# A change to a kernel

A Trainium2 kernel in raw Bass. Each change is traced through the code before it is run; then its result is given, and at the end why.

## The inputs

From the reference program:

~~~python
D_MODEL = 1024
BATCH = 1
SEQ = 512
DEPTH = 1
GRID_W = 64
CTX_LEN = 256
D_MIX = D_MODEL
RET_DIM = 64
RET_WIDTH = D_MIX // 2
RET_HEADS = RET_WIDTH // RET_DIM
RWKV_DIM = 64
RWKV_WIDTH = D_MIX - RET_WIDTH
RWKV_HEADS = RWKV_WIDTH // RWKV_DIM
DECAY_LORA = 64
ICLR_LORA = 64
GATE_LORA = 128
CHUNK = 128
CONV_W = 3
N_EXPERTS = 16
EC_CAPACITY = 2
D_EXPERT = D_MODEL
ROPE_BASE = 10000.0
NORM_EPS = 1e-6
RWKV_GN_EPS = 64e-5
RET_COLS = 5 * RET_WIDTH
RWKV_SPLITS = (RWKV_WIDTH, RWKV_WIDTH, RWKV_WIDTH, DECAY_LORA, DECAY_LORA, ICLR_LORA, GATE_LORA, GATE_LORA)
RWKV_COLS = sum(RWKV_SPLITS)
D_IN = RET_COLS + RWKV_COLS
DEPTH_2 = 2
N_MIXERS = 3
HEAD_DIM = 64
EPS = 1e-6
NEG_INF = -1e30
A_HEADS = D_MODEL // HEAD_DIM
A_WINDOWS = (128, 512, 2048)
A_DILATIONS = (1, 4, 16)
A_GROUPS = len(A_WINDOWS)
ROPE_THETA = 500000.0
ROPE_DIMS = HEAD_DIM // 4
B_CONV_WIDTH = 3
C_Q_HEADS = D_MODEL // HEAD_DIM
C_KV_HEADS = 4
C_THETA = 10000.0
Q_BLOCK = 128
D_FF = 4 * D_MODEL
def setup_inputs(seed=0):
    out = dict(first_inputs(seed))
    for name, value in second_inputs(seed + 1).items():
        if name != "x":
            out[name + "_2"] = value
    return out
def setup_inputs(seed=0):
    import zlib
    import numpy as np
    out = dict(_drawn_inputs(seed))
    spreads = {}
    factors = {'rwkv_lnx_b': 8.0,
     'norm1_2': 2.787,
     'a_q_gain_2': 8.0,
     'a_k_gain_2': 8.0,
     'norm2_2': 3.792}
    for name, (base, spread) in spreads.items():
        noise = np.random.default_rng([zlib.crc32(name.encode()), seed]).standard_normal(out[name].shape)
        drawn = base * np.exp(spread * noise) if base else spread * noise
        out[name] = __import__('jax').numpy.asarray(drawn.astype(out[name].dtype))
    for name, factor in factors.items():
        out[name] = (out[name] * factor).astype(out[name].dtype)
    return out
~~~

## The kernel

This version passes the check below. Parts that the changes do not touch are left out, as marked.

~~~python
from contextlib import ExitStack
import numpy as np
import concourse.bass as bass
from concourse import mybir
F32 = mybir.dt.float32
F32R = mybir.dt.float32r
U32 = mybir.dt.uint32
ALU = mybir.AluOpType
ACT = mybir.ActivationFunctionType
AX = mybir.AxisListType.X
P = 128
D = 1024
# ... lines 13 to 16 left out
NT = T // P
# ... lines 18 to 58 left out
        self.slot, self.before = [], []
# ... lines 60 to 1294 left out
        elif hp in (0, 3):
# ... lines 1296 to 2339 left out
N_GROUP = 6
PER_GROUP = 6 * NT
N_SLOT = N_GROUP * PER_GROUP
LAST_TURN = N_SLOT - 4
LAST_STARTS = [LAST_TURN + t for t in (1, 2, 4, 6)]
N_TIME = N_SLOT + 14
def dilated_units():
    units = []
    for n in range(N_GROUP):
        per = 2 if n % 3 == 0 else 1
        for u in range(4 * per):
            s = PER_GROUP * (n + 1) + 2 + 2 * u if n + 1 < N_GROUP else LAST_STARTS[u]
            units.append((n, u // per, u % per, s))
    return units
def dilated(nc, g, f, groups, acc, spill, tables, restore, moves, num, md, o_tok, o_hi, o_lo, others, ahead):
# ... lines 2355 to 2390 left out
    with ExitStack() as tmp, nc.Block() as block:
# ... lines 2392 to 2420 left out
        def _(pe):
            w = None
            tp_free, pv_free = None, None
            def project(m):
                nonlocal w
                part, r, j = m // NT // 2, m // NT % 2, m % NT
                n = m // PER_GROUP
# ... lines 2428 to 2431 left out
                if m >= N_SLOT:
# ... lines 2433 to 2458 left out
                for j in range(NT):
                    last = nc.tensor.transpose(tp[:, j], f.q[:, j, c], g.ident[:])
                last.then_inc(q_turned, 1)
                tp_free = (q_written, 4 * n + hp + 1)
                if pv_free:
                    pe.wait_ge(*pv_free)
                for j in range(NT):
                    last = nc.tensor.transpose(k_bank[:, j * P:(j + 1) * P], f.k[:, j, c], g.ident[:])
                last.then_inc(k_turned, 1)
                pv_free = (k_written, 4 * n + hp + 1)
            def score(u):
                n, hp, i, s = units[u]
                near = is_near(n)
                pe.wait_ge(q_written, 4 * n + hp + 1)
                pe.wait_ge(k_written, 4 * n + hp + 1)
                if u:
                    pe.wait_ge(masked, 2 * u)
                for i, j in enumerate(tiles(u)):
                    first = j * P if near else HALO + j * P
                    if not near:
                        pieces = [(j, j + 1)]
                    else:
                        pieces = [(j - 1, j + 1)] if j else [(NT - 1, NT), (0, 1)]
                    c = 0
                    for lo, hi in pieces:
                        for e in range(2):
                            d = slice(HD * e, HD * (e + 1))
                            last = nc.tensor.matmul(by_query(n, sc[e][:])[:, i, c:c + (hi - lo) * P], f.qT[d, hp, first:first + P],
                                                    f.kT[d, hp, lo * P:hi * P], start=True, stop=True)
                        c += (hi - lo) * P
                last.then_inc(scored, 1)
            def turn(u, e):
                nonlocal tp_free
                n = 2 * u + e
                pe.wait_ge(*tp_free)
                if u == len(units) - 4:
                    stay_busy(nc, g, tp[:, 0], (10, 14)[e])
                pe.wait_ge(exped, n + 1)
                for c in range(NT):
                    last = nc.tensor.transpose(tp[:, c], f.s[n % 4][:, c], g.ident[:])
                last.then_inc(turned, 1)
                tp_free = (copied, n + 1)
            def apply(u, e):
                nonlocal pv_free
                n, hp, i, s = units[u]
                near = is_near(n)
                pe.wait_ge(copied, 2 * u + e + 1)
                if i == 0:
                    pe.wait_ge(*pv_free)
                h = slice((2 * hp + e) * HD, (2 * hp + e + 1) * HD)
                n_key = 2 if near else 1
                for i, j in enumerate(tiles(u)):
                    for c in range(n_key):
                        last = nc.tensor.matmul(pv[:, e, j], f.pT[e][:, n_key * i + c], groups[n].v[:, (j + c - 1) % NT if near else j, h],
                                                start=(c == 0), stop=(c == n_key - 1))
                last.then_inc(applied, 1)
                if e and u + 1 == len(units) or e and units[u + 1][0:2] != (n, hp):
                    pv_free = (kept, 4 * n + hp + 1)
            def turn_out(c):
                nonlocal tp_free
                pe.wait_ge(*tp_free)
                if c == 0:
                    stay_busy(nc, g, tp[:, 0], 17)
                    pe.wait_ge(out_ready, 1)
                for j in range(NT):
                    last = nc.tensor.transpose(tp[:, j], o_tok[:, j, c * P:(c + 1) * P], g.ident[:])
                last.then_inc(o_turned, 1)
                tp_free = (o_lowered, c + 1)
            def turn_last(c):
                if c == 3:
                    pe.wait_ge(*tp_free)
                    stay_busy(nc, g, tp[:, 0], 10)
                pe.wait_ge(out_ready, 2 + c)
                if c < 2:
                    pe.wait_ge(masked, 2 * len(units))
                else:
                    pe.wait_ge(o_lowered, 4 + c - 1)
                for j in range(NT):
                    last = nc.tensor.transpose(sc[c % 2][:, j], o_tok[:, j, c * P:(c + 1) * P], g.ident[:])
                last.then_inc(o_turned, 1)
# ... lines 2539 to 2545 stand in the diff
                    if 0 <= t < 4:
                        turn_in(n, t)
                for u, (n, hp, i, s) in enumerate(units):
                    if m == s:
                        score(u)
                    if m == s + 3:
                        turn(u, 0)
                    if m == s + 4:
                        turn(u, 1)
                        apply(u, 0)
                    if m == s + 5:
                        apply(u, 1)
                if OUT_FIRST <= m < OUT_FIRST + 4:
                    turn_out(m - OUT_FIRST)
                if m - 7 in LAST_STARTS:
                    turn_last(LAST_STARTS.index(m - 7))
        @block.scalar
        def _(act):
            def empty(m):
                part, j = m // NT // 2, m % NT
                n = part // 3
                if part == 0 and j == 0:
                    act.wait_ge(spilled, 16)
                if n and j == 0:
                    if part % 3 == 0:
                        act.wait_ge(q_turned, 4 * n)
                    elif part % 3 == 1:
                        act.wait_ge(k_turned, 4 * n)
                    elif n >= 2:
                        act.wait_ge(applied, 2 * (group_units[n - 2][-1] + 1))
                if j + 1 < NT:
                    act.wait_ge(filled, (NT - 1) * part + j + 1)
                else:
                    act.wait_ge(st.used, p0 + m // NT + 1)
                if part % 3 < 2:
                    if j == 0 and part % 3:
                        act.wait_ge(normed, 4 * n + 2)
                    elif j == 0 and n == 3:
                        act.wait_ge(num_moved, moved)
                    elif j == 0 and n > 3:
                        act.wait_ge(out_ready, 1)
                    nc.scalar.activation(groups[n].sq[:, j], flat(acc[j][:]), ACT.Square).then_inc(sq_written, 1)
                nc.scalar.copy((f.q, f.k, groups[n].v)[part % 3][:, j, :], flat(acc[j][:])).then_inc(emptied, 1)
            def root(i):
                act.wait_ge(meaned, i + 1)
                nc.scalar.activation(f.rt[:, i % 2], f.ms[:, i % 2], ACT.Sqrt).then_inc(rooted, 1)
            def write_q(n, hp):
                act.wait_ge(q_turned, 4 * n + hp + 1)
                if is_near(n):
                    nc.scalar.copy(f.qT[:, hp, 0:HALO], flat(tp[:])[:, T - HALO:T])
                nc.scalar.copy(f.qT[:, hp, HALO:HALO + T], flat(tp[:])).then_inc(q_written, 1)
            def exps(u, e):
                n, hp, i, s = units[u]
                h = 2 * hp + e
                act.wait_ge(maxed, 2 * u + e + 1)
                for i, j in enumerate(tiles(u)):
                    x = by_query(n, f.s[(2 * u + e) % 4][:])[:, i]
                    last = nc.scalar.activation(x, x, ACT.Exp, bias=groups[n].md[:, j, 0, h:h + 1], accum_out=groups[n].md[:, j, 1, h:h + 1])
                last.then_inc(exped, 1)
            def copy(u, e):
                n = 2 * u + e
                act.wait_ge(turned, n + 1)
                if n >= 2:
                    act.wait_ge(applied, n - 1)
                nc.scalar.copy(f.pT[e][:], tp[:]).then_inc(copied, 1)
            def weigh(i, x):
                act.wait_ge(shifted, i + 1)
                nc.scalar.activation(x, x, ACT.Exp).then_inc(weighed, 1)
            def round_out(half, c):
                act.wait_ge(o_turned, 4 * half + c + 1)
                nc.scalar.copy(o_hi[half][:, c], flat((sc[c % 2] if half else tp)[:])).then_inc(o_rounded, 1)
            st.round_until(act, p0 + 2)
            for k in range(LEAD, KD):
                ahead.round(act, k)
            for m in range(N_TIME):
                for u, (n, hp, i, s) in enumerate(units):
                    if m == s + 4:
                        copy(u, 0)
                    if m == s + 5:
                        copy(u, 1)
                for n in range(N_GROUP):
                    t = m - (PER_GROUP * (n + 1) if n + 1 < N_GROUP else LAST_TURN)
                    if 0 <= t < 4:
                        write_q(n, t)
                if m and m <= N_SLOT and (m - 1) // NT % 2:
                    empty(m - 1)
                if m and m <= N_SLOT and m % NT == 0:
# ... lines 2633 to 2643 left out
                if m == PAIR_WEIGHTS:
# ... lines 2645 to 2648 left out
                if OUT_FIRST <= m < OUT_FIRST + 4:
                    round_out(0, m - OUT_FIRST)
# ... lines 2651 to 2656 left out
        def _(dve):
# ... lines 2658 to 2762 left out
                step.link(dve, V.tensor_tensor(wt[:, 0, :, h], top[:, :, h], low[:, 2, :, h], ALU.min))
                step.mark(V.tensor_tensor(wd[:, 0, :, h], wt[:, 0, :, h], top[:, :, h], ALU.subtract))
                V.tensor_tensor(wd[:, 1, :, h], wt[:, 0, :, h], low[:, 2, :, h], ALU.subtract).then_inc(shifted, 1)
                step.settle(dve)
            def last_weights(i):
                h = slice(4 * i, 4 * i + 4)
                dve.wait_ge(weighed, 3 + i)
                dve.wait_ge(exped, 2 * (group_units[5][2 * i + 1] + 1))
                step.mark(V.tensor_tensor(wt[:, 0, :, h], wd[:, 0, :, h], wt[:, 2, :, h], ALU.mult))
                step.mark(V.tensor_tensor(wt[:, 1, :, h], wd[:, 1, :, h], den[:, 2, :, h], ALU.mult))
                step.settle(dve)
                step.link(dve, V.tensor_tensor(wt[:, 0, :, h], wt[:, 0, :, h], wt[:, 1, :, h], ALU.add))
                step.link(dve, V.reciprocal(wt[:, 0, :, h], wt[:, 0, :, h]))
                step.link(dve, V.tensor_tensor(wd[:, 0:2, :, h], wd[:, 0:2, :, h], every(wt[:, 0, :, h], 2), ALU.mult))
                step.link(dve, V.tensor_tensor(num[:, 0, :, h], num[:, 0, :, h], wide(wd[:, 0, :, h]), ALU.mult))
            def keep_last(hp):
                h = slice(2 * hp, 2 * hp + 2)
                dve.wait_ge(applied, 2 * (group_units[5][hp] + 1))
                weights = wd[:, 1, :, h].rearrange("p j e -> p e j").unsqueeze(3).to_broadcast([P, 2, NT, HD])
                V.tensor_tensor(by_pair(num[:, 2, :, h]), pv[:], weights, ALU.mult).then_inc(kept, 1)
                dve.wait_ge(kept, 21 + hp)
                out = o_tok.rearrange("p j (h d) -> p j h d", d=HD)[:, :, h]
                V.tensor_tensor(out, num[:, 0, :, h], num[:, 2, :, h], ALU.add).then_inc(out_ready, 1)
            def reduce_out(half, c):
                dve.wait_ge(o_rounded, 4 * half + c + 1)
                V.tensor_tensor(o_lo[half][:, c], flat((sc[c % 2] if half else tp)[:]), o_hi[half][:, c].bitcast(F32),
                                ALU.subtract).then_inc(o_lowered, 1)
            for k in range(LEAD, KD):
                ahead.lower(dve, k)
            for m in range(N_TIME):
                for u, (n, hp, i, s) in enumerate(units):
                    if m == s + 6 and (u + 1 == len(units) or units[u + 1][0:2] != (n, hp)):
                        if n + 1 < N_GROUP:
                            keep(n, hp)
                        else:
                            keep_last(hp)
                    if m == s + 1:
                        maxima(u, 0)
                        maxima(u, 1)
                for n in range(N_GROUP):
                    t = m - (PER_GROUP * (n + 1) if n + 1 < N_GROUP else LAST_TURN)
                    if 0 <= t < 4:
                        write_k(n, t)
                for i in range(2 * N_GROUP):
                    if m == norm_slots(i)[0] - 1:
                        sum_squares(i, 0, NT - 1)
                    for slot, do in zip(norm_slots(i), (mean, scale, rotate)):
                        if m != slot:
                            continue
                        if i + 1 < 2 * N_GROUP or do is mean:
                            do(i)
                        elif do is scale:
                            scale(i, slice(0, GH // 2))
                            rotate(i, slice(0, GH // 2))
                        else:
                            scale(i, slice(GH // 2, GH))
                            rotate(i, slice(GH // 2, GH))
                if m == FIRST_WEIGHTS:
                    first_shift()
                if m == FIRST_WEIGHTS + 1:
                    first_weights()
                for i in range(3):
                    if m == FIRST_WEIGHTS + 2 + i:
                        weight(i)
                if m == FIRST_WEIGHTS + 6:
                    first_sum()
                if m == PAIR_WEIGHTS:
                    pair_shift()
                if m == PAIR_WEIGHTS + 1:
                    pair_weights()
                for i in range(3):
                    if m == PAIR_WEIGHTS + 1 + i:
                        pair_sum(i)
                for i in range(2):
                    if m == LAST_WEIGHTS[i]:
                        last_shift(i)
                    if m == LAST_WEIGHTS[i] + 1:
                        last_weights(i)
                if OUT_FIRST <= m < OUT_FIRST + 4:
                    reduce_out(0, m - OUT_FIRST)
                if m - 7 in LAST_STARTS:
# ... lines 2844 to 2850 stand in the diff
    return (first, first + 1, first + 2) if i == 2 * N_GROUP - 1 else (first, first + 2, first + 4)
def mlp_order():
    NP, quarters = D // PW, FF // D
    order = [(1, 0, n) for n in range(NP)]
    for q in range(quarters):
        if q + 1 < quarters:
            order.append((1, q + 1, 0))
        order += [(2, q, n) for n in range(NP)]
        if q + 1 < quarters:
            order += [(1, q + 1, n) for n in range(1, NP)]
    return order
def mlp(nc, g, nm, yT, x, banks, ahead, norm_of=None, store=None):
    sem, st = g.sem, g.stream
    p0 = st.taken
    NP = D // PW
    order = mlp_order()
    positive = sem(nm + "_relu_ready")
    squared = sem(nm + "_squared")
    rounded = sem(nm + "_rounded")
    hidden = sem(nm + "_hidden_ready")
    filled = sem(nm + "_filled")
    emptied = sem(nm + "_emptied")
    with ExitStack() as tmp, nc.Block() as block:
        hid = tmp.enter_context(nc.sbuf_tensor(nm + "_hid", [P, 2, KD, T], F32))
        hid_lo = g.twin(nm + "_hid_lo", [P, 2, KD, T], F32R)
        hid_hi = tmp.enter_context(nc.sbuf_tensor(nm + "_hid_hi", [P, 2, KD, T], F32R))
        hid_parts = (hid_hi[:], hid_lo[:])
        up, acc = [banks[0:2], banks[2:4]], banks[4:8]
        norm = norm_of(tmp, [b[:] for b in banks]) if norm_of else None
        added = sem(nm + "_tiles_added")
        @block.sync
        def _(sp):
            st.load_until(sp, p0 + len(order))
            if store:
                for j in range(NT):
                    sp.wait_ge(added, j + 1)
                    sp.dma_start(store[1][:, j], x[:, j]).then_inc(store[0], 16)
                sp.wait_ge(store[0], 16 * NT)
        @block.tensor
        def _(pe):
            for kind, q, n in order:
                i = NP * q + n
                w = st.take_split(pe)
                if kind == 1:
                    if i >= 2:
                        pe.wait_ge(squared, i - 1)
                    for h in range(2):
                        left, right = lambda a, k: w[a][:, k, h * P:(h + 1) * P], lambda b, k: yT[b][:, k, :]
                        if i + h == 0:
                            dense_behind(nc, up[0][0][:], left, right, lambda k: ahead.ready(pe, k))
                        else:
                            last = dense(nc, up[i % 2][h][:], left, right)
                else:
                    if n < 2:
                        pe.wait_ge(hidden, NP * q + NP // 2 * (n + 1))
                    for j in range(NT):
                        u = NT * (2 * q + n // 2) + j
                        if n % 2 == 0 and u >= NT:
                            pe.wait_ge(emptied, u - NT + 1)
                        last = dense_half(nc, acc[j][:], lambda a, k: hid_parts[a][:, q % 2, k, j * P:(j + 1) * P],
                                          lambda b, k: w[b][:, k, :], n % 2)
                        if n % 2 and j + 1 < NT:
                            last.then_inc(filled, 1)
                last.then_inc(st.used, 1)
            if norm:
                pe.wait_ge(squared, NP * (FF // D))
                norm.turn(pe, busy=(0, 9, 0))
        @block.gpsimd
        def _(pool):
            st.reduce_until(pool, p0 + len(order) + (1 if norm else 0))
        @block.scalar
        def _(act):
            for k in range(LEAD, KD):
                ahead.round(act, k)
            st.round_until(act, p0 + 2)
            for t, (kind, q, n) in enumerate(order):
                if t + 1 == len(order):
                    continue
                act.wait_ge(st.used, p0 + t + 1)
                if kind == 1:
# ... lines 2931 to 3446 left out
~~~

## The check

Each version is built for the chip and then run in the instruction-level simulator with its race detector on. The run must end, and the outputs must be finite and agree with the reference within bounds. A version can fail by a data race, a semaphore race, a deadlock, NaN or inf, wrong values, a read of memory that it has not written, or a refusal by the build. The simulator fills memory that was never written with NaN and refuses most reads of bytes that still belong to an earlier tile.

## Change 1, to the kernel above

~~~diff
--- before.py
+++ after.py
@@ -2539,7 +2539,7 @@
             for m in range(N_TIME):
                 if m < N_SLOT:
                     project(m)
-                elif m < N_SLOT + 2 * NT and m % 2 == 0:
+                elif m < N_SLOT + 2 * NT and m % 2 == 1:
                     project(N_SLOT + (m - N_SLOT) // 2)
                 for n in range(N_GROUP):
                     t = m - (PER_GROUP * (n + 1) if n + 1 < N_GROUP else LAST_TURN)
@@ -2844,7 +2844,7 @@
                     reduce_out(1, LAST_STARTS.index(m - 7))
 FIRST_WEIGHTS = 3 * PER_GROUP + 21
 PAIR_WEIGHTS = 5 * PER_GROUP + 14
-OUT_FIRST = 5 * PER_GROUP + 14
+OUT_FIRST = 5 * PER_GROUP + 6
 LAST_WEIGHTS = (LAST_TURN + 5, LAST_TURN + 8)
 def norm_slots(i):
     first = PER_GROUP * (i // 2) + 8 * (i % 2 + 1)
~~~

### Trace

**Step 1, the hunks.**
- Hunk 1: in the PE loop, `m % 2 == 0` becomes `m % 2 == 1` for the late `project` calls. This touches only the turns at which `project(N_SLOT + ...)` is issued.
- Hunk 2: `OUT_FIRST` goes from `5 * PER_GROUP + 14` to `5 * PER_GROUP + 6`. It sets when `turn_out` (PE, writes `tp`), `round_out(0, c)` (ACT, reads `tp`, writes `o_hi[0]`) and `reduce_out(0, c)` (DVE, reads `tp`, writes `o_lo[0]`) run. Semaphores: `out_ready`, `o_turned`, `o_rounded`, `o_lowered`, `copied`.

**Step 2, constants.** With a 512-row sequence, NT = 4. PER_GROUP = 24, N_SLOT = 144, LAST_TURN = 140, LAST_STARTS = [141, 142, 144, 146], N_TIME = 158. `OUT_FIRST` was 134 and becomes 126.

**Step 3, hunk 1 by hand.** The old turns are 144, 146, 148, 150, with arguments 144 to 147. The new turns are 145, 147, 149, 151; `(145 - 144) // 2` is 0 and `(151 - 144) // 2` is 3, so the arguments are again 144 to 147. No call is lost or repeated; each moves one turn later. The body under `if m >= N_SLOT:` is left out, so what these calls wait on cannot be settled from the print.

**Step 4, is `out_ready` already 1 at m = 126?** `empty` for n = 4 waits `act.wait_ge(out_ready, 1)`. Part 12 covers project slots 96 to 103, and its second half is emptied from m = 101. `FIRST_WEIGHTS + 6` is 72 + 21 + 6 = 99, where DVE runs `first_sum()`. Its body is left out, but the ACT wait at 101 must be met well before 126, so an earlier increment must exist. This wait is not the obstacle.

**Step 5, who uses `tp` around 126?** The units of n = 0 to 3 number 8 + 4 + 4 + 8 = 24, so group 4 has units 24 to 27 (`per` is 1). `s = PER_GROUP * (n + 1) + 2 + 2 * u` gives 122, 124, 126, 128. PE runs `turn(u, 0)` at s + 3 and `turn(u, 1)` at s + 4: turns 125 and 126 for unit 24, 127 and 128 for unit 25, 129 and 130 for unit 26, 131 and 132 for unit 27. The old `OUT_FIRST` of 134 lay after all of them; the new range 126 to 129 lies among them. The question is whether the handover of `tp` still works.

**Step 6, PE at m = 126.** The unit loop comes first: `turn(24, 1)` has n = 2·24 + 1 = 49 and leaves `tp_free = (copied, n + 1)`, that is (`copied`, 50). `apply(24, 0)` needs `copied` ≥ 49. Then `turn_out(0)` begins with `pe.wait_ge(*tp_free)`, so PE stands until `copied` reaches 50. Only after that are the transposes issued and `last.then_inc(o_turned, 1)` reached.

**Step 7, ACT at m = 126.** The unit loop has `if m == s + 4: copy(u, 0)` and `if m == s + 5: copy(u, 1)`. At 126 it runs `copy(24, 0)`, n = 48, which brings `copied` to 49. `copy(24, 1)`, which brings it to 50, belongs to m = 127. Later in turn 126 comes `round_out(0, 0)`, whose first line is `act.wait_ge(o_turned, 4 * half + c + 1)`, that is `o_turned` ≥ 1.

**Step 8, does anything break the circle?** PE needs `copied` 50, which comes only from ACT's `copy(24, 1)`, queued behind `round_out(0, 0)`. ACT needs `o_turned` 1, which comes from PE's `turn_out(0)`; the other printed source, `turn_last`, is later on PE (first at m = 148). The Trainium skill's PSUM page states that ScalarE's queue is strict FIFO, and ACT's wait stands in program order, so the copy cannot overtake it. The circle holds on every schedule. In the old placement `turn_out(0)` at 134 waited for `copied` 56, from `copy(27, 1)` at m = 133, one turn before `round_out`; that order was sound.

**Step 9, the rest.** DVE's `reduce_out(0, 0)` at 126 waits `o_rounded` ≥ 1 behind ACT and stalls too. No overwrite of `tp` arises before the stall, since PE still honours `tp_free`. `o_tok` is rewritten only by `keep_last`, first at m = 148, behind `reduce_out` on DVE.

**Step 10, forecast.** Hunk 1 shows no fault in the printed lines. Hunk 2 makes PE wait for `copied` = 50 while ACT waits for `o_turned` = 1, each owed by the other's later instruction. This is certain and comes at m = 126, before any turn altered by hunk 1. A deadlock is expected.

Verdict before the run: it deadlocks (chance of passing: 2 in 100).

### Result

The version deadlocked.

~~~text
DeadlockException: Deadlock detected!
simulate(): machine quiescent with 47 timeline(s) still parked — deadlock:
  core 0 I-14423: parked on SemWait { wait: SyncWait { sync_type: semaphore, id: 110, ant_name: Some("panels_used"), wait_mode: sem_ge_imm, wait_value: Some(272), wait_reg: None }, receive_overhead_ns: 0 }
  core 0 I-17090: parked on SemWait { wait: SyncWait { sync_type: semaphore, id: 185, ant_name: Some("a_turned_copied"), wait_mode: sem_ge_imm, wait_value: Some(50), wait_reg: None }, receive_overhead_ns: 29 }
  core 0 I-18464: parked on SemWait { wait: SyncWait { sync_type: semaphore, id: 191, ant_name: Some("a_o_turned"), wait_mode: sem_ge_imm, wait_value: Some(1), wait_reg: None }, receive_overhead_ns: 8 }
[cut]
~~~

## Why change 1 failed

Another version passed the same check. Against the failing version:

~~~diff
--- before.py
+++ after.py
@@ -2843,8 +2843,8 @@
                 if m - 7 in LAST_STARTS:
                     reduce_out(1, LAST_STARTS.index(m - 7))
 FIRST_WEIGHTS = 3 * PER_GROUP + 21
-PAIR_WEIGHTS = 5 * PER_GROUP + 14
-OUT_FIRST = 5 * PER_GROUP + 6
+PAIR_WEIGHTS = 5 * PER_GROUP + 18
+OUT_FIRST = 5 * PER_GROUP + 14
 LAST_WEIGHTS = (LAST_TURN + 5, LAST_TURN + 8)
 def norm_slots(i):
     first = PER_GROUP * (i // 2) + 8 * (i % 2 + 1)
~~~

The two engines wait on each other at m = 126, the first output turn when `OUT_FIRST` is 126. On PE, `turn(24, 1)` sets `tp_free = (copied, n + 1)` with n = 49. `turn_out(0)` then begins with `pe.wait_ge(*tp_free)`, so it needs `copied` ≥ 50: the message shows I-17090 parked on `a_turned_copied` at 50.

On ACT, turn 126 runs `copy(24, 0)`, which makes `copied` 49, and then `round_out(0, 0)`, which waits for `o_turned` ≥ 1: I-18464 is parked on `a_o_turned` at 1. The increment to 50 is in `copy(24, 1)`, at m = 127, behind that wait. The increment of `o_turned` is in `turn_out(0)`, behind PE's wait. The parked `panels_used` wait is likely downstream.

The repair's `OUT_FIRST = 5 * PER_GROUP + 14` restores 134. The last group 4 copy, `copy(27, 1)`, falls at 133 and makes `copied` 56, so the circle is cured. By the printed lines, ending this circle does not need the move of `PAIR_WEIGHTS`, but no run isolates it.

The rule comes from the code's semaphore waits and the PSUM page's strict FIFO for ScalarE, with PE's own transposes also behind its wait. A chip would hang too; not run there.

The trace in hindsight. The forecast was right. Steps 6 to 8 decided it, and the message confirms both waited values, 50 and 1. Step 9 is false in "first at m = 148": `keep_last` runs at s + 6, and the first of `LAST_STARTS` is 141, so it is 147. Step 9's "`o_tok` is rewritten only by `keep_last`" rests on left-out bodies such as `pair_sum`. Step 3 left open what the late `project` calls wait on; the passing version keeps the odd turns, so they pass the check there, with `PAIR_WEIGHTS` moved as well. Step 4's inference about an earlier `out_ready` increment holds: ACT parked in turn 126, past its own `out_ready` ≥ 1 wait of turn 101, so the increment had come; that it is in `first_sum` is not printed.

To carry over. When a stage that shares a buffer is moved to an earlier turn among its other users, check for each engine that the increment its wait needs is not queued behind another engine's wait on that same stage.
